# Compressed-branch score masking and shift in the attention mixer's vector-engine stream, split into two stages and rescheduled around the window masks

A Trainium2 kernel in raw Bass, reviewed for correctness before it was run.

## The reference

~~~python
import math
import jax, jax.numpy as jnp
from jax import lax
import numpy as np
D_MODEL = 1024
BATCH = 1
SEQ = 512
DEPTH = 2
N_EVEN = (DEPTH + 1) // 2
N_ODD = DEPTH // 2
ALPHA = (2.0 * DEPTH) ** 0.25
BETA = (8.0 * DEPTH) ** -0.25
LN_EPS = 1e-5
NEG_INF = -1e30
D_S5 = D_MODEL // 2
S5_GROUP = 16
S5_GROUPS = D_S5 // S5_GROUP
S5_STATE = 64
DT_MIN = 0.001
DT_MAX = 0.1
D_CONV = D_MODEL // 2
CONV_WIDTH = 31
EVEN_IN = D_S5 + 2 * D_CONV
HEAD_DIM = 64
N_HEADS = D_MODEL // HEAD_DIM
N_KV_HEADS = 4
GQA = N_HEADS // N_KV_HEADS
CMP_LEN = 32
CMP_STRIDE = 16
SEL_LEN = 64
N_SELECT = 16
WINDOW = 512
Q_BLOCK = 64
FORCE_BONUS = 1e4
ROPE_THETA = 10000.0
Q_WIDTH = N_HEADS * HEAD_DIM
KV_WIDTH = N_KV_HEADS * HEAD_DIM
GATE_WIDTH = 3 * N_HEADS
ODD_IN = Q_WIDTH + 6 * KV_WIDTH + GATE_WIDTH
N_EXPERTS = 64
TOP_K = 8
D_EXPERT = D_MODEL // 4
D_SHARED = D_MODEL // 4
ROUTE_SCALE = 2.5
EXPERT_BLOCK = 128
kernel_name = "s5_conformer_nsa_moe_hybrid"
def layer_norm(x, g, b):
    xf = x.astype(jnp.float32)
    mu = xf.mean(-1, keepdims=True)
    var = jnp.square(xf - mu).mean(-1, keepdims=True)
    return ((xf - mu) * lax.rsqrt(var + LN_EPS) * g + b).astype(x.dtype)
def rope(t, pos):
    half = HEAD_DIM // 2
    inv = ROPE_THETA ** (-jnp.arange(half, dtype=jnp.float32) / half)
    ang = pos.astype(jnp.float32)[:, None] * inv[None, :]
    cos, sin = jnp.cos(ang)[None, :, None, :], jnp.sin(ang)[None, :, None, :]
    t1, t2 = t[..., :half], t[..., half:]
    return jnp.concatenate([t1 * cos - t2 * sin, t1 * sin + t2 * cos], axis=-1).astype(t.dtype)
def masked_softmax(s, mask):
    p = jax.nn.softmax(jnp.where(mask, s.astype(jnp.float32), NEG_INF), axis=-1)
    return jnp.where(mask, p, 0.0)
def _complex_affine_combine(e1, e2):
    a1r, a1i, b1r, b1i = e1
    a2r, a2i, b2r, b2i = e2
    return (a2r * a1r - a2i * a1i,
            a2r * a1i + a2i * a1r,
            a2r * b1r - a2i * b1i + b2r,
            a2r * b1i + a2i * b1r + b2i)
def s5_branch(u, lam_re, lam_im, log_dt, b_re, b_im, c_re, c_im, d_skip, w_glu, b_glu):
    f32 = jnp.float32
    bsz, seq, _ = u.shape
    u = u.astype(f32).reshape(bsz, seq, S5_GROUPS, S5_GROUP)
    lam_re, lam_im = lam_re.astype(f32), lam_im.astype(f32)
    dt = jnp.exp(log_dt.astype(f32))[:, None]
    decay = jnp.exp(lam_re * dt)
    a_re, a_im = decay * jnp.cos(lam_im * dt), decay * jnp.sin(lam_im * dt)
    den = lam_re ** 2 + lam_im ** 2
    f_re = ((a_re - 1.0) * lam_re + a_im * lam_im) / den
    f_im = (a_im * lam_re - (a_re - 1.0) * lam_im) / den
    b_re, b_im = b_re.astype(f32), b_im.astype(f32)
    bb_re = f_re[..., None] * b_re - f_im[..., None] * b_im
    bb_im = f_re[..., None] * b_im + f_im[..., None] * b_re
    bu_re = jnp.einsum('blgh,gph->blgp', u, bb_re)
    bu_im = jnp.einsum('blgh,gph->blgp', u, bb_im)
    shp = bu_re.shape
    _, _, x_re, x_im = lax.associative_scan(
        _complex_affine_combine,
        (jnp.broadcast_to(a_re, shp), jnp.broadcast_to(a_im, shp), bu_re, bu_im), axis=1)
    y = (jnp.einsum('blgp,ghp->blgh', x_re, c_re.astype(f32))
         - jnp.einsum('blgp,ghp->blgh', x_im, c_im.astype(f32))
         + d_skip.astype(f32) * u)
    y = jax.nn.gelu(y.reshape(bsz, seq, D_S5))
    return y * jax.nn.sigmoid(y @ w_glu.astype(f32) + b_glu.astype(f32))
def conv_branch(v, cv_w, cv_b, ln_g, ln_b):
    val, gate = jnp.split(v, 2, axis=-1)
    h = val * jax.nn.sigmoid(gate)
    h = lax.conv_general_dilated(h, cv_w[:, None, :].astype(h.dtype), (1,), [(CONV_WIDTH - 1, 0)],
                                 dimension_numbers=('NWC', 'WIO', 'NWC'),
                                 feature_group_count=D_CONV) + cv_b
    return jax.nn.silu(layer_norm(h, ln_g, ln_b))
def even_mixer(x, w_in, b_in, lam_re, lam_im, log_dt, b_re, b_im, c_re, c_im, d_skip,
               w_glu, b_glu, cv_w, cv_b, cv_ln_g, cv_ln_b, w_out):
    h = x @ w_in + b_in
    y_a = s5_branch(h[..., :D_S5], lam_re, lam_im, log_dt, b_re, b_im, c_re, c_im,
                    d_skip, w_glu, b_glu).astype(x.dtype)
    y_b = conv_branch(h[..., D_S5:], cv_w, cv_b, cv_ln_g, cv_ln_b)
    return jnp.concatenate([y_a, y_b], axis=-1) @ w_out
def compress(t, w, pe):
    seq = t.shape[1]
    n_cmp = (seq - CMP_LEN) // CMP_STRIDE + 1
    idx = np.arange(n_cmp)[:, None] * CMP_STRIDE + np.arange(CMP_LEN)[None, :]
    tb = t[:, idx]
    return jnp.einsum('bnlhd,lde->bnhe', tb + pe[:, None, :], w)
def nsa_mixer(x, w_in, cmp_w_k, cmp_w_v, cmp_pe_k, cmp_pe_v, w_out):
    bsz, seq, _ = x.shape
    n_q = seq // Q_BLOCK
    n_cmp = (seq - CMP_LEN) // CMP_STRIDE + 1
    n_sb = seq // SEL_LEN
    n_sel = min(N_SELECT, n_sb)
    pos = jnp.arange(seq)
    sizes = [Q_WIDTH] + [KV_WIDTH] * 6 + [GATE_WIDTH]
    q, kc, vc, ks, vs, kw, vw, gl = jnp.split(x @ w_in, np.cumsum(sizes)[:-1].tolist(), axis=-1)
    kv = lambda t: t.reshape(bsz, seq, N_KV_HEADS, HEAD_DIM)
    q = rope(q.reshape(bsz, seq, N_HEADS, HEAD_DIM), pos) * (HEAD_DIM ** -0.5)
    kc, ks, kw = rope(kv(kc), pos), rope(kv(ks), pos), rope(kv(kw), pos)
    vc, vs, vw = kv(vc), kv(vs), kv(vw)
    gates = jax.nn.sigmoid(gl.astype(jnp.float32)).astype(x.dtype)
    k_cmp = compress(kc, cmp_w_k, cmp_pe_k)
    v_cmp = compress(vc, cmp_w_v, cmp_pe_v)
    cmp_end = jnp.arange(n_cmp) * CMP_STRIDE + CMP_LEN - 1
    c_start = np.arange(n_cmp) * CMP_STRIDE
    s_start = np.arange(n_sb) * SEL_LEN
    overlap = jnp.asarray(((c_start[:, None] < s_start[None, :] + SEL_LEN)
                           & (c_start[:, None] + CMP_LEN > s_start[None, :])).astype(np.float32))
    k_sb = ks.reshape(bsz, n_sb, SEL_LEN, N_KV_HEADS, HEAD_DIM).transpose(0, 3, 1, 2, 4)
    v_sb = vs.reshape(bsz, n_sb, SEL_LEN, N_KV_HEADS, HEAD_DIM).transpose(0, 3, 1, 2, 4)
    k_wp = jnp.pad(kw, ((0, 0), (WINDOW, 0), (0, 0), (0, 0)))
    v_wp = jnp.pad(vw, ((0, 0), (WINDOW, 0), (0, 0), (0, 0)))
    b_idx = jnp.arange(bsz)[:, None, None, None]
    h_idx = jnp.arange(N_KV_HEADS)[None, :, None, None]
    blk = jnp.arange(n_sb)
    sel_off = jnp.arange(SEL_LEN)
    win_off = jnp.arange(WINDOW + Q_BLOCK)
    def query_block(args):
        qb, gb, q0 = args
        t = q0 + jnp.arange(Q_BLOCK)
        p_c = masked_softmax(jnp.einsum('bqhgd,bnhd->bhgqn', qb, k_cmp),
                             cmp_end[None, :] <= t[:, None])
        o_c = jnp.einsum('bhgqn,bnhd->bqhgd', p_c.astype(qb.dtype), v_cmp)
        imp = jnp.einsum('bhgqn,ns->bhqs', p_c, overlap)
        cur = t // SEL_LEN
        allowed = blk[None, :] <= cur[:, None]
        forced = (blk[None, :] == 0) | (blk[None, :] == cur[:, None]) | (blk[None, :] == cur[:, None] - 1)
        score = jnp.where(allowed, imp + FORCE_BONUS * forced, -1.0)
        top, idx = lax.top_k(score, n_sel)
        k_sel = k_sb[b_idx, h_idx, idx].reshape(bsz, N_KV_HEADS, Q_BLOCK, n_sel * SEL_LEN, HEAD_DIM)
        v_sel = v_sb[b_idx, h_idx, idx].reshape(bsz, N_KV_HEADS, Q_BLOCK, n_sel * SEL_LEN, HEAD_DIM)
        kpos = (idx[..., None] * SEL_LEN + sel_off).reshape(bsz, N_KV_HEADS, Q_BLOCK, n_sel * SEL_LEN)
        m_s = jnp.repeat(top >= 0, SEL_LEN, axis=-1) & (kpos <= t[:, None])
        p_s = masked_softmax(jnp.einsum('bqhgd,bhqkd->bhgqk', qb, k_sel), m_s[:, :, None])
        o_s = jnp.einsum('bhgqk,bhqkd->bqhgd', p_s.astype(qb.dtype), v_sel)
        k_w = lax.dynamic_slice_in_dim(k_wp, q0, WINDOW + Q_BLOCK, axis=1)
        v_w = lax.dynamic_slice_in_dim(v_wp, q0, WINDOW + Q_BLOCK, axis=1)
        wpos = q0 - WINDOW + win_off
        dist = t[:, None] - wpos[None, :]
        m_w = (wpos[None, :] >= 0) & (dist >= 0) & (dist < WINDOW)
        p_w = masked_softmax(jnp.einsum('bqhgd,bkhd->bhgqk', qb, k_w), m_w)
        o_w = jnp.einsum('bhgqk,bkhd->bqhgd', p_w.astype(qb.dtype), v_w)
        return gb[..., 0:1] * o_c + gb[..., 1:2] * o_s + gb[..., 2:3] * o_w
    q_blocks = q.reshape(bsz, n_q, Q_BLOCK, N_KV_HEADS, GQA, HEAD_DIM).swapaxes(0, 1)
    g_blocks = gates.reshape(bsz, n_q, Q_BLOCK, N_KV_HEADS, GQA, 3).swapaxes(0, 1)
    starts = jnp.arange(n_q, dtype=jnp.int32) * Q_BLOCK
    o = lax.map(query_block, (q_blocks, g_blocks, starts))
    return o.swapaxes(0, 1).reshape(bsz, seq, Q_WIDTH) @ w_out
def moe(x, router_w, router_b, w_gate, w_up, w_down, s_gate, s_up, s_down):
    bsz, seq, d = x.shape
    n = bsz * seq
    xt = x.reshape(n, d)
    scores = jax.nn.sigmoid(xt.astype(jnp.float32) @ router_w.astype(jnp.float32))
    _, idx = lax.top_k(scores + router_b.astype(jnp.float32), TOP_K)
    gate = jnp.take_along_axis(scores, idx, axis=1)
    gate = gate / gate.sum(-1, keepdims=True) * ROUTE_SCALE
    n_assign = n * TOP_K
    flat_e = idx.reshape(-1)
    flat_tok = jnp.arange(n_assign, dtype=jnp.int32) // TOP_K
    order = jnp.argsort(flat_e)
    e_sorted = flat_e[order]
    counts = jnp.bincount(flat_e, length=N_EXPERTS)
    padded = (counts + EXPERT_BLOCK - 1) // EXPERT_BLOCK * EXPERT_BLOCK
    pad_end = jnp.cumsum(padded)
    pad_start = pad_end - padded
    start = jnp.cumsum(counts) - counts
    dest = pad_start[e_sorted] + jnp.arange(n_assign) - start[e_sorted]
    n_rows = -(-n_assign // EXPERT_BLOCK) * EXPERT_BLOCK + N_EXPERTS * EXPERT_BLOCK
    n_blk = n_rows // EXPERT_BLOCK
    row_tok = jnp.full((n_rows,), n, jnp.int32).at[dest].set(flat_tok[order])
    row_gate = jnp.zeros((n_rows,), jnp.float32).at[dest].set(gate.reshape(-1)[order]).astype(x.dtype)
    blk_exp = jnp.minimum(jnp.searchsorted(pad_end, jnp.arange(n_blk) * EXPERT_BLOCK, side='right'),
                          N_EXPERTS - 1)
    x_pad = jnp.concatenate([xt, jnp.zeros((1, d), xt.dtype)], axis=0)
    def expert_rows(args):
        tok, g, e = args
        xb = x_pad[tok]
        h = jax.nn.silu(xb @ w_gate[e]) * (xb @ w_up[e])
        return (h @ w_down[e]) * g[:, None]
    y_rows = lax.map(expert_rows, (row_tok.reshape(n_blk, EXPERT_BLOCK),
                                   row_gate.reshape(n_blk, EXPERT_BLOCK), blk_exp))
    routed = jnp.zeros((n + 1, d), x.dtype).at[row_tok].add(y_rows.reshape(n_rows, d))[:n]
    shared = (jax.nn.silu(xt @ s_gate) * (xt @ s_up)) @ s_down
    return (routed + shared).reshape(bsz, seq, d)
def setup_inputs(seed: int = 0) -> dict:
    key = jax.random.key(seed)
    keys = iter(jax.random.split(key, 48))
    f32 = jnp.float32
    nrm = lambda shape, scale: jax.random.normal(next(keys), shape, f32) * scale
    NE, NO, G, P, HC = N_EVEN, N_ODD, S5_GROUPS, S5_STATE, S5_GROUP
    d_mix = D_S5 + D_CONV
    return {
        "x": nrm((BATCH, SEQ, D_MODEL), 1.0),
        "ev_w_in": nrm((NE, D_MODEL, EVEN_IN), D_MODEL ** -0.5),
        "ev_b_in": nrm((NE, EVEN_IN), 0.02),
        "s5_lam_re": -0.5 + nrm((NE, G, P), 0.01),
        "s5_lam_im": math.pi * jnp.arange(P, dtype=f32) + nrm((NE, G, P), 0.01),
        "s5_log_dt": jax.random.uniform(next(keys), (NE, G), f32, math.log(DT_MIN), math.log(DT_MAX)),
        "s5_b_re": nrm((NE, G, P, HC), (2.0 * HC) ** -0.5),
        "s5_b_im": nrm((NE, G, P, HC), (2.0 * HC) ** -0.5),
        "s5_c_re": nrm((NE, G, HC, P), P ** -0.5),
        "s5_c_im": nrm((NE, G, HC, P), P ** -0.5),
        "s5_d": nrm((NE, G, HC), 1.0),
        "s5_w_glu": nrm((NE, D_S5, D_S5), D_S5 ** -0.5),
        "s5_b_glu": nrm((NE, D_S5), 0.02),
        "cv_w": nrm((NE, CONV_WIDTH, D_CONV), CONV_WIDTH ** -0.5),
        "cv_b": nrm((NE, D_CONV), 0.02),
        "cv_ln_g": 1.0 + nrm((NE, D_CONV), 0.02),
        "cv_ln_b": nrm((NE, D_CONV), 0.02),
        "ev_w_out": nrm((NE, d_mix, D_MODEL), d_mix ** -0.5 * BETA),
        "od_w_in": nrm((NO, D_MODEL, ODD_IN), D_MODEL ** -0.5),
        "cmp_w_k": nrm((NO, CMP_LEN, HEAD_DIM, HEAD_DIM), (CMP_LEN * HEAD_DIM) ** -0.5),
        "cmp_w_v": nrm((NO, CMP_LEN, HEAD_DIM, HEAD_DIM), (CMP_LEN * HEAD_DIM) ** -0.5),
        "cmp_pe_k": nrm((NO, CMP_LEN, HEAD_DIM), 0.1),
        "cmp_pe_v": nrm((NO, CMP_LEN, HEAD_DIM), 0.1),
        "od_w_out": nrm((NO, Q_WIDTH, D_MODEL), Q_WIDTH ** -0.5 * BETA),
        "ln1_g": 1.0 + nrm((DEPTH, D_MODEL), 0.02),
        "ln1_b": nrm((DEPTH, D_MODEL), 0.02),
        "ln2_g": 1.0 + nrm((DEPTH, D_MODEL), 0.02),
        "ln2_b": nrm((DEPTH, D_MODEL), 0.02),
        "router_w": nrm((DEPTH, D_MODEL, N_EXPERTS), D_MODEL ** -0.5),
        "router_b": nrm((DEPTH, N_EXPERTS), 0.01),
        "ex_w_gate": nrm((DEPTH, N_EXPERTS, D_MODEL, D_EXPERT), D_MODEL ** -0.5),
        "ex_w_up": nrm((DEPTH, N_EXPERTS, D_MODEL, D_EXPERT), D_MODEL ** -0.5),
        "ex_w_down": nrm((DEPTH, N_EXPERTS, D_EXPERT, D_MODEL), D_EXPERT ** -0.5 * BETA),
        "sh_w_gate": nrm((DEPTH, D_MODEL, D_SHARED), D_MODEL ** -0.5),
        "sh_w_up": nrm((DEPTH, D_MODEL, D_SHARED), D_MODEL ** -0.5),
        "sh_w_down": nrm((DEPTH, D_SHARED, D_MODEL), D_SHARED ** -0.5 * BETA),
    }
def reference(x, ev_w_in, ev_b_in, s5_lam_re, s5_lam_im, s5_log_dt, s5_b_re, s5_b_im, s5_c_re,
              s5_c_im, s5_d, s5_w_glu, s5_b_glu, cv_w, cv_b, cv_ln_g, cv_ln_b, ev_w_out,
              od_w_in, cmp_w_k, cmp_w_v, cmp_pe_k, cmp_pe_v, od_w_out,
              ln1_g, ln1_b, ln2_g, ln2_b, router_w, router_b, ex_w_gate, ex_w_up, ex_w_down,
              sh_w_gate, sh_w_up, sh_w_down):
    h = x
    for layer in range(DEPTH):
        i = layer // 2
        if layer % 2 == 0:
            mix = even_mixer(h, ev_w_in[i], ev_b_in[i], s5_lam_re[i], s5_lam_im[i], s5_log_dt[i],
                             s5_b_re[i], s5_b_im[i], s5_c_re[i], s5_c_im[i], s5_d[i],
                             s5_w_glu[i], s5_b_glu[i], cv_w[i], cv_b[i], cv_ln_g[i], cv_ln_b[i],
                             ev_w_out[i])
        else:
            mix = nsa_mixer(h, od_w_in[i], cmp_w_k[i], cmp_w_v[i], cmp_pe_k[i], cmp_pe_v[i],
                            od_w_out[i])
        h = layer_norm(ALPHA * h + mix, ln1_g[layer], ln1_b[layer])
        ffn = moe(h, router_w[layer], router_b[layer], ex_w_gate[layer], ex_w_up[layer],
                  ex_w_down[layer], sh_w_gate[layer], sh_w_up[layer], sh_w_down[layer])
        h = layer_norm(ALPHA * h + ffn, ln2_g[layer], ln2_b[layer])
    return h
_drawn_inputs = setup_inputs
def setup_inputs(seed=0):
    import zlib
    import numpy as np
    out = dict(_drawn_inputs(seed))
    spreads = {}
    factors = {'ev_b_in': 3.154,
     's5_lam_re': 200.0,
     's5_b_glu': 8.0,
     'cv_ln_g': 3.087,
     'cv_ln_b': 3.298,
     'cmp_pe_k': 200.0,
     's5_lam_im': 29.152,
     's5_log_dt': 30.576,
     's5_b_re': 31.976,
     's5_b_im': 31.312,
     's5_c_re': 28.112,
     's5_c_im': 37.472}
    for name, (base, spread) in spreads.items():
        noise = np.random.default_rng([zlib.crc32(name.encode()), seed]).standard_normal(out[name].shape)
        drawn = base * np.exp(spread * noise) if base else spread * noise
        out[name] = __import__('jax').numpy.asarray(drawn.astype(out[name].dtype))
    for name, factor in factors.items():
        out[name] = (out[name] * factor).astype(out[name].dtype)
    return out
~~~

## The kernel before

This version passed the check below.

Parts that the change does not touch are left out, as marked.

~~~python
from contextlib import ExitStack
import numpy as np
from concourse import mybir
from concourse.bass import IndirectOffsetOnAxis, ds
BF16 = mybir.dt.bfloat16
F32, F32R, U32, I32 = mybir.dt.float32, mybir.dt.float32r, mybir.dt.uint32, mybir.dt.int32
ALU, ACT, AX = mybir.AluOpType, mybir.ActivationFunctionType, mybir.AxisListType
class Names:
    pass
P = 128
SEQ, D, NT = 512, 1024, 4
KC = D // P
E, TOPK, DE = 64, 8, 256
HC = DE // P
ALPHA, EPS, ROUTE_SCALE = 4.0 ** 0.25, 1e-5, 2.5
HP = P // 2
STEPS, SLOTS = 3, 4
MIN_ROUNDS, MAX_ROUNDS = SEQ * TOPK // P // SLOTS, 32
NBT = 1 + SLOTS * (MAX_ROUNDS - 1) + 2
NBP = NBT + 2
FIRST = 0
NLIST = 10
TABLES = 5
class Part:
# ... lines 25 to 34 left out
    def sb(self, name, shape, dtype=F32):
        return self.stack.enter_context(self.nc.sbuf_tensor(f"{self.name}_{name}", shape, dtype))
    def ps(self, name, shape, dtype=F32):
        return self.stack.enter_context(self.nc.psum_tensor(f"{self.name}_{name}", shape, dtype))
    def sem(self, name):
        self.sems.append(self.nc.alloc_semaphore(f"{self.name}_{name}"))
# ... lines 41 to 58 left out
def moe_layer(nc, g, w, layer, out=None):
    with Part(nc, f"moe{layer}") as s:
# ... lines 61 to 121 left out
        ON_DVE, EARLY = (4, 4, 4, 5), 3
# ... lines 123 to 874 left out
HD, NH, NKV, WIN_ROWS = 64, 16, 4, 31
NCMP, CSTRIDE, CLEN = (SEQ - 32) // 16 + 1, 16, 32
def constant_table():
# ... lines 878 to 883 left out
    parts = {
        "ident": np.eye(P), "upto": p[:, None] <= p[None, :], "ones": np.ones((P, P)), "negones": -np.ones((P, P)),
        "rowno": np.repeat(p[:, None], P, 1), "slotno": np.repeat(p[None, :] + 1, P, 0),
        "thresholds": np.where((p == FIRST)[:, None], np.tile(np.concatenate([[-1.0], np.arange(1, 4) * P]), 2)[None, :],
# ... lines 888 to 904 left out
def load_constants(nc, g, const_dram, where):
    cs = nc.alloc_sbuf_tensor("const_sb", [P, const_dram.shape[1]], F32)
    g.c = {k: cs[:, a:b] for k, (a, b) in where.items()}
    g.const_sb = cs
def make_wide(nc, g):
    g.wide = nc.alloc_sbuf_tensor("wide", [P, KC, D], F32)
    g.wide_landed = nc.alloc_semaphore("wide_landed")
# ... lines 912 to 957 left out
TAPS, CT, PLAIN = 31, 4, 1
PAIRED = CT - PLAIN
NJ = G * NS // P
LC = P // GS
NCH = SEQ // LC
NPAIR = (TAPS + 1) // 2
QJ = NJ // 4
ROUND = 1.5 * 2.0 ** 23
TURN_HI, TURN_LO = 6.28125, 6.283185307179586 - 6.28125
TWO_PI = 6.283185
COLS = {}
# ... lines 969 to 972 left out
NCOLS = COLS["ident2"][1]
def even_layout(w):
# ... lines 975 to 978 left out
    parts = [col(w["ev_b_in"][0]), col(w["s5_b_glu"][0]), col(w["cv_b"][0]), col(w["cv_ln_g"][0]), col(w["cv_ln_b"][0]),
# ... lines 980 to 983 left out
             across(np.arange(LC + 1)), across(LC * np.arange(NCH)), np.tile(np.eye(HP, dtype=np.float32), (2, 1))]
# ... lines 985 to 1268 left out
def s5_and_conv(nc, g, e, yT):
    with Part(nc, "s5") as s:
        HALF = NJ // 2
# ... lines 1272 to 1498 left out
QCOL, KC_COL, VC_COL, KS_COL, VS_COL, KW_COL, VW_COL, GL_COL, ODD_IN = 0, 1024, 1280, 1536, 1792, 2048, 2304, 2560, 2608
SCALE = HD ** -0.5
def odd_layout(w):
# ... lines 1502 to 1504 left out
    tables = np.concatenate([np.tile(w[k][0].T, (2, 1)) for k in ("cmp_pe_k", "cmp_pe_v")], axis=1)
    return np.ascontiguousarray(win), wout, np.ascontiguousarray(tables)
def odd_mixer(nc, g, w, yT):
    units = 8 * NT
    with Part(nc, "odd") as s:
# ... lines 1510 to 1552 left out
        NR = len(roped_tiles)
# ... lines 1554 to 1556 left out
        def host(d):
            return max(d - 1, 0) * NT
        def hosted(n):
            return [d for d in range(8) if host(d) == n]
        def c_before(n):
# ... lines 1562 to 1604 left out
        def _(pe):
            def scores(n, out, key, done):
# ... lines 1607 to 1610 left out
                                   a.kT[key][rows, pair, 0:(i + 1) * P], start=True, stop=True)
                if out is bSel:
                    for c, d in enumerate(hosted(n)):
                        pair, j, _ = where(NT * d)
                        for i in range(NT):
                            for half in range(2):
                                rows = slice(64 * half, 64 * half + 64)
                                mm = pe.matmul(out[:, half, (c + 1) * P + 32 * i:(c + 1) * P + 32 * i + 32],
                                               a.qT[rows, NU * pair + j, i * P:(i + 1) * P], a.kcmp[rows, pair, :],
                                               start=True, stop=True)
                mm.then_inc(done, 1)
            def sel_scores(n):
                if n:
                    pe.wait_ge(masked, 4 * n - 2)
                    pe.wait_ge(c_masked, c_before(n - 1))
                scores(n, bSel, "ks", sel_done)
            def win_scores(n):
                if n:
                    pe.wait_ge(masked, 4 * n)
                scores(n, bWin, "kw", win_done)
            def turns(n, hb):
                i, turn = where(n)[2], turn_of[n, hb]
                pe.wait_ge(scaled, 4 * n + hb + 1)
                if turn >= 2:
                    wait_evac(pe, turn - 2)
                else:
                    pe.wait_ge(v_ready, NT)
                for k in range(i + 1):
                    mm = pe.transpose(bT[turn % 2][:, k * P:(k + 1) * P], prob[n % 5][:, hb, k * P:(k + 1) * P], g.c["ident"])
                mm.then_inc(t_done, 1)
            def compressed_turns(d):
                turn = turn_of["c", d]
                pe.wait_ge(c_scaled, d + 1)
                wait_evac(pe, turn - 2)
                for i in range(NT):
                    mm = pe.transpose(bT[turn % 2][0:64, i * P:(i + 1) * P], cp[d % 2][:, i].rearrange("p h n -> p (h n)"), g.c["ident"])
                mm.then_inc(t_done, 1)
            def values(n):
                pair, j, i = where(n)
                d = n // NT
                if n % NT == 0:
                    wait_evac(pe, turn_of["c", d])
                    if d >= 2:
                        pe.wait_ge(o_copied, d - 1)
                    else:
                        pe.wait_ge(vcmp_ready, 1)
                    pe.matmul(bO[d % 2][:, :], a.vcmp[:, pair, :], cpT[d % 2][:, :], start=True, stop=False)
                for hb in range(4):
                    wait_evac(pe, turn_of[n, hb])
                for k in range(i + 1):
                    for b in range(2):
                        for half in range(2):
                            rows = slice(64 * half, 64 * half + 64)
                            dims = slice(P * pair + 64 * half, P * pair + 64 * half + 64)
                            mm = pe.matmul(bO[d % 2][rows, i * P:(i + 1) * P], a.v[:, k, b, dims],
                                           pT[n % 2][:, 2 * b + half, k * P:(k + 1) * P],
                                           start=False, stop=(n % NT == NT - 1 and k == i and b == 1))
                mm.then_inc(pv_done, 1)
            def token_values(i):
                if i == 1:
                    pe.wait_ge(vc_ready, NP2)
                elif i == 2:
                    pe.wait_ge(cmp_ready, 3)
                elif i == 3:
                    pe.wait_ge(v_ready, 2)
                selected, near = value_banks[i]
                for k in range(KC):
                    pe.matmul(selected[:, 0:256], g.xT[:, k, i * P:(i + 1) * P], win[:, k, VS_COL - KC_COL:KW_COL - KC_COL],
                              start=(k == 0), stop=(k == KC - 1))
                    mm = pe.matmul(near[:, 0:256 + 3 * NH], g.xT[:, k, i * P:(i + 1) * P], win[:, k, VW_COL - KC_COL:ODD_IN - KC_COL],
                                   start=(k == 0), stop=(k == KC - 1))
                mm.then_inc(v_done, 1)
            pe.wait_ge(g.wide_landed, in_weights)
            for n in range(NR):
                cols, _ = roped_tiles[n]
                if n >= 2 * NU:
                    pe.wait_ge(landed[0 if n < 2 * NU + NP2 else 1], 16)
                if n >= 2:
                    pe.wait_ge(raw_ready, n - 1)
                for k in range(KC):
                    mm = pe.matmul(bO[n % 2][:, :], cols[:, k], g.xT[:, k, :], start=(k == 0), stop=(k == KC - 1))
                mm.then_inc(done, 1)
            for u in range(NP2):
                for k in range(KC):
                    mm = pe.matmul(bT[u][:, :], win[:, k, VC_COL - KC_COL + P * u:VC_COL - KC_COL + P * u + P], g.xT[:, k, :],
                                   start=(k == 0), stop=(k == KC - 1))
                mm.then_inc(v_done, 1)
            token_values(0)
            for k in range(2):
                pe.wait_ge(cw_landed[k], 32)
            pe.wait_ge(pe_landed, 32)
            pe.wait_ge(cleared, 4)
            pe.wait_ge(roped, 2 * NU + NP2)
            pe.wait_ge(vc_ready, NP2)
            pe.wait_ge(raw_ready, NR)
            for n in range(CLEN):
                for k, name in enumerate(("kc", "vc")):
                    for half in range(2):
                        rows, outs = slice(64 * half, 64 * half + 64), slice(64 * (half ^ k), 64 * (half ^ k) + 64)
                        mm = pe.matmul(bO[k][outs, 0:(NP2 + 1) * NCMP], a.cw[k][rows, n, :],
                                       a.kT[name][rows, :, n:n + CSTRIDE * (NCMP - 1) + 1:CSTRIDE],
                                       start=(n == 0), stop=(n == CLEN - 1))
            mm.then_inc(cmp_done, 1)
            token_values(1)
            pe.wait_ge(roped, NR)
            pe.wait_ge(v_ready, 1)
            pe.wait_ge(cmp_ready, 1)
            sel_scores(0)
            win_scores(0)
            token_values(2)
            sel_scores(1)
            win_scores(1)
            token_values(3)
            pe.wait_ge(v_ready, 3)
            for u in range(NP2):
                mm = pe.transpose(bO[0][0:64, u * P:(u + 1) * P], vT[:, u, :], g.c["ident"])
            mm.then_inc(vt_done, 1)
            for k in range(1, units + 4):
                if k + 1 < units:
                    sel_scores(k + 1)
                if 3 <= k <= units + 2:
                    turns(k - 3, 0)
                    turns(k - 3, 1)
                    for d in c_turns(k):
                        compressed_turns(d)
                if k + 1 < units:
                    win_scores(k + 1)
                if 3 <= k <= units + 2:
                    turns(k - 3, 2)
                    turns(k - 3, 3)
                if k >= 4:
                    values(k - 4)
        def take_turn(eng, copy, n, hb):
            turn, width = turn_of[n, hb], (where(n)[2] + 1) * P
            eng.wait_ge(t_done, turn + 1)
            if n >= 2 and hb < 2:
                eng.wait_ge(pv_done, n - 1)
            return copy(pT[n % 2][:, hb, 0:width], bT[turn % 2][:, 0:width])
        @block.scalar
        def _(act):
            copy = lambda out, in_: act.activation(out, in_, ACT.Copy)
            def exponentials(k, hbs):
                for hb in hbs:
                    width = (where(k)[2] + 1) * P
                    act.wait_ge(masked, 4 * k + hb + 1)
                    if k >= 2 and hb == 0:
                        act.wait_ge(coef_ready, k - 1)
                    act.activation(prob[k % 5][:, hb, 0:width], prob[k % 5][:, hb, 0:width], ACT.Exp, scale=-1.0,
                                   bias=low[k % 2][:, hb:hb + 1], accum_out=total[k % 2][:, hb:hb + 1]).then_inc(exp_ready, 1)
            def take_values(i):
                act.wait_ge(v_done, NP2 + i + 1)
                selected, near = value_banks[i]
                act.activation(a.v[:, i, 0], selected[:, 0:256], ACT.Copy)
                act.activation(a.v[:, i, 1], near[:, 0:256], ACT.Copy)
                act.activation(a.gates[:, i], near[:, 256:256 + 3 * NH], ACT.Sigmoid).then_inc(v_ready, 1)
            for n in range(NR):
                act.wait_ge(done, n + 1)
                if n >= 2:
                    act.wait_ge(turned_ready, n - 1)
                act.activation(raw[:, n % 2, :], bO[n % 2][:, :], ACT.Copy, scale=-SCALE if n < 2 * NU else 1.0).then_inc(raw_ready, 1)
            for u in range(NP2):
                act.wait_ge(v_done, u + 1)
                act.activation(a.kT["vc"][:, u, :], bT[u][:, :], ACT.Copy).then_inc(vc_ready, 1)
            for k in range(units + 6):
                if k < 2:
                    for i in ((0, 1), (2,))[k]:
                        take_values(i)
                elif k == 2:
                    take_values(3)
                turned = 4 <= k <= units + 3
                if turned:
                    take_turn(act, copy, k - 4, 0).then_inc(evac_a, 1)
                if k < units:
                    exponentials(k, (0, 1))
                if turned:
                    for d in c_turns(k - 1):
                        turn = turn_of["c", d]
                        act.wait_ge(t_done, turn + 1)
                        if d >= 2:
                            act.wait_ge(pv_done, NT * (d - 2) + 1)
                        copy(cpT[d % 2][:, :], bT[turn % 2][0:64, :]).then_inc(evac_a, 1)
                    take_turn(act, copy, k - 4, 2).then_inc(evac_a, 1)
                if k < units:
                    exponentials(k, (2, 3))
                    for d in hosted(k):
                        act.wait_ge(c_shifted, d + 1)
                        flat = cp[d % 2][:].rearrange("p i h n -> p (i h n)")
                        act.activation(flat, flat, ACT.Exp, scale=-1.0).then_inc(c_exp, 1)
                if k >= 9 and k % NT == 1:
                    d = k // NT - 2
                    pair, j, _ = where(NT * d)
                    act.wait_ge(pv_done, NT * d + NT)
                    copy(yT[:, NU * pair + j, :], bO[d % 2][:, :]).then_inc(o_copied, 1)
        @block.vector
        def _(dve):
            def mask(n, hb):
                i, width = where(n)[2], (where(n)[2] + 1) * P
                bank, half = (bSel, bWin)[hb // 2], hb % 2
                dve.tensor_tensor_reduce(prob[n % 5][:, hb, 0:width], bank[:, half, 0:width], g.c["causal"][:, (NT - 1 - i) * P:NT * P],
                                         1.0, 3e38, ALU.add, ALU.min, low[n % 2][:, hb:hb + 1]).then_inc(masked, 1)
            def compressed_low(d, c):
                if d >= 2:
                    dve.wait_ge(t_done, turn_of["c", d - 2] + 1)
                dve.tensor_tensor(cp[d % 2][:].rearrange("p i h n -> p h i n"),
                                  bSel[:, :, (c + 1) * P:(c + 2) * P].rearrange("p h (i n) -> p h i n", n=32),
                                  g.c["cmpmask"].rearrange("p (i n) -> p i n", n=32).unsqueeze(1).to_broadcast([P, 2, NT, 32]),
                                  ALU.add).then_inc(c_masked, 1)
                dve.wait_ge(c_masked, d + 1)
                dve.tensor_reduce(clow[:], cp[d % 2][:], AX.X, ALU.min).then_inc(c_low, 1)
                dve.wait_ge(c_low, d + 1)
                dve.tensor_tensor(cp[d % 2][:], cp[d % 2][:], clow[:].unsqueeze(3).to_broadcast([P, NT, 2, 32]),
                                  ALU.subtract).then_inc(c_shifted, 1)
            def compressed_scale(d):
                pair, j, _ = where(NT * d)
                dve.wait_ge(c_exp, d + 1)
                dve.tensor_reduce(csum[:], cp[d % 2][:], AX.X, ALU.add).then_inc(c_sum, 1)
                dve.wait_ge(c_sum, d + 1)
                dve.reciprocal(cinv[:], csum[:]).then_inc(c_inv, 1)
                dve.wait_ge(c_inv, d + 1)
                dve.tensor_tensor(ccoef[:], cinv[:], gates[:, :, pair, :, j, 0], ALU.mult).then_inc(c_coef, 1)
                dve.wait_ge(c_coef, d + 1)
                dve.tensor_tensor(cp[d % 2][:], cp[d % 2][:], ccoef[:].unsqueeze(3).to_broadcast([P, NT, 2, 32]),
                                  ALU.mult).then_inc(c_scaled, 1)
            def coefficients(n):
                pair, j, i = where(n)
                dve.wait_ge(exp_ready, 4 * n + 4)
                if n:
                    dve.wait_ge(coef_ready, n)
                dve.reciprocal(inv[:], total[n % 2][:]).then_inc(inv_ready, 1)
                dve.wait_ge(inv_ready, n + 1)
                if n >= 3:
                    dve.wait_ge(scaled, 4 * n - 8)
                dve.tensor_tensor(coef[n % 3][:].rearrange("p (b a) -> p b a", a=2), inv[:].rearrange("p (b a) -> p b a", a=2),
                                  gates[:, i, pair, :, j, 1:3].rearrange("p a b -> p b a"), ALU.mult).then_inc(coef_ready, 1)
            for n in range(NR):
                dve.wait_ge(raw_ready, n + 1)
                if n >= 2:
                    dve.wait_ge(roped, n - 1)
                dve.tensor_tensor(turned[:, n % 2, 0, :], raw[:, n % 2, :], g.c["cos"], ALU.mult)
                for q in range(0, P, HD // 2):
                    b = q ^ (HD // 2)
                    last = dve.tensor_tensor(turned[b:b + HD // 2, n % 2, 1, :], raw[q:q + HD // 2, n % 2, :],
                                             g.c["sin"][q:q + HD // 2, :], ALU.mult)
                last.then_inc(turned_ready, 1)
            dve.wait_ge(cmp_done, 1)
            for k in range(2):
                dve.tensor_copy(shift[:, k:k + 1], bO[k][:, NP2 * NCMP:NP2 * NCMP + 1]).then_inc(shift_ready, 1)
            dve.wait_ge(shift_ready, 2)
            dve.wait_ge(cleared, 4)
            for k, rows, out in ((0, slice(0, P), a.kcmp[:, :, 0:NCMP]), (1, slice(64, P), vT[0:64, :, 0:NCMP]),
                                 (1, slice(0, 64), vT[64:P, :, 32:32 + NCMP])):
                dve.tensor_scalar(out, bO[k][rows, 0:NP2 * NCMP].rearrange("p (u n) -> p u n", u=NP2),
                                  shift[rows, k:k + 1], None, ALU.add).then_inc(cmp_ready, 1)
            dve.wait_ge(v_ready, 1)
            first = a.gates[:, 0, :].rearrange("p (h b) -> p h b", b=3)[:, :, 0]
            dve.tensor_scalar(first, first, g.c["anycmp"], None, ALU.mult).then_inc(gate_ready, 1)
            dve.wait_ge(gate_ready, 1)
            dve.wait_ge(roped, NR)
            for k in range(units + 4):
                if k < units:
                    dve.wait_ge(sel_done, k + 1)
                    if k == 3:
                        dve.wait_ge(v_done, NP2 + NT)
                    if k >= 5:
                        dve.wait_ge(t_done, turn_of[k - 5, 3] + 1)
                    if k >= 2:
                        dve.wait_ge(exp_ready, 4 * k - 4)
                    mask(k, 0)
                    mask(k, 1)
                    for c, d in enumerate(hosted(k)):
                        compressed_low(d, c)
                if 4 <= k <= units + 3:
                    take_turn(dve, dve.tensor_copy, k - 4, 1).then_inc(evac_v, 1)
                if k < units:
                    dve.wait_ge(win_done, k + 1)
                    mask(k, 2)
                    mask(k, 3)
                if 1 <= k <= units:
                    coefficients(k - 1)
                    if k == 1:
                        dve.wait_ge(v_ready, NT)
                    for d in hosted(k - 1):
                        compressed_scale(d)
                    if k == 1:
                        dve.wait_ge(vt_done, 1)
                        dve.tensor_copy(a.vcmp[:].rearrange("n u d -> n (u d)"), bO[0][0:64, 0:NP2 * P]).then_inc(vcmp_ready, 1)
                if k >= 4:
                    take_turn(dve, dve.tensor_copy, k - 4, 3).then_inc(evac_v, 1)
def expert_layout(w):
    layers, experts = w["ex_w_gate"].shape[:2]
    parts = [w[k].reshape(layers, experts, P, -1) for k in ("ex_w_gate", "ex_w_up", "ex_w_down")]
    return np.ascontiguousarray(np.concatenate(parts, axis=3))
def program(nc, w, out, where):
    g = Names()
    g.h_dram = [nc.dram_tensor(f"h{layer}", (SEQ, D), F32, kind="Internal").ap() for layer in range(2)]
    g.y_dram = [nc.dram_tensor(f"y{layer}", (SEQ * TOPK, D), F32, kind="Internal").ap() for layer in range(2)]
    g.u_dram, g.y_s5_dram = (nc.dram_tensor(k, (DS5, LC, NCH), F32, kind="Internal").ap() for k in ("u_s5", "y_s5"))
    load_constants(nc, g, w["const_table"], where)
    g.x = nc.alloc_sbuf_tensor("x_sb", [P, NT, D], F32)
    g.xT = nc.alloc_sbuf_tensor("xT", [P, KC, SEQ], F32)
    make_wide(nc, g)
    g.ident_loaded, g.consts_loaded, g.x_loaded = (nc.alloc_semaphore(k) for k in ("ident_loaded", "consts_loaded", "x_loaded"))
    even_mixer(nc, g, w, g.xT)
    moe_layer(nc, g, w, 0)
    odd_mixer(nc, g, w, g.xT)
    moe_layer(nc, g, w, 1, out[0])
AS_THEY_ARE = ["x", "ev_w_in", "s5_w_glu", "ev_w_out", "cmp_w_k", "cmp_w_v", "ln1_g", "ln1_b", "ln2_g", "ln2_b", "router_w",
               "router_b", "sh_w_gate", "sh_w_up", "sh_w_down"]
def kernel(**inputs):
    import concourse.bacc as bacc
    from concourse.bass_utils import run_bass_kernel_spmd
    w = {k: np.asarray(v) for k, v in inputs.items()}
    arrays = {k: np.ascontiguousarray(w[k]) for k in AS_THEY_ARE}
    arrays["const_table"], where = constant_table()
    arrays["ex_weights"] = expert_layout(w)
    arrays["columns"], arrays["b_states"], arrays["c_states"] = even_layout(w)
    arrays["od_w_in_heads"], arrays["od_w_out_heads"], arrays["pe_columns"] = odd_layout(w)
    nc = bacc.Bacc("TRN2", target_bir_lowering=False, num_devices=1)
    ins = {k: nc.dram_tensor(f"in_{k}", v.shape, mybir.dt.from_np(v.dtype), kind="ExternalInput").ap() for k, v in arrays.items()}
    out = nc.dram_tensor("out", (1, SEQ, D), F32, kind="ExternalOutput").ap()
    program(nc, ins, out, where)
    r = run_bass_kernel_spmd(nc, [{f"in_{k}": v for k, v in arrays.items()}], core_ids=[0])
    return r.results[0]["out"]
~~~

## The change

The vector engine's handling of the compressed scores is split in two. `compressed_mask` copies the masked scores out of `bSel` into `cp` right after the selection masks, so PE gets its PSUM columns back early. `compressed_shift`, which finds the row minimum and subtracts it, now runs after the two window masks. The window masks that ScalarE needs for `exponentials(k, (2, 3))` are therefore no longer held up by the compressed reduction, whose result ScalarE uses only after those exponentials.

~~~diff
--- before.py
+++ after.py
@@ -1807,15 +1807,16 @@
                 i, width = where(n)[2], (where(n)[2] + 1) * P
                 bank, half = (bSel, bWin)[hb // 2], hb % 2
                 dve.tensor_tensor_reduce(prob[n % 5][:, hb, 0:width], bank[:, half, 0:width], g.c["causal"][:, (NT - 1 - i) * P:NT * P],
                                          1.0, 3e38, ALU.add, ALU.min, low[n % 2][:, hb:hb + 1]).then_inc(masked, 1)
-            def compressed_low(d, c):
+            def compressed_mask(d, c):
                 if d >= 2:
                     dve.wait_ge(t_done, turn_of["c", d - 2] + 1)
                 dve.tensor_tensor(cp[d % 2][:].rearrange("p i h n -> p h i n"),
                                   bSel[:, :, (c + 1) * P:(c + 2) * P].rearrange("p h (i n) -> p h i n", n=32),
                                   g.c["cmpmask"].rearrange("p (i n) -> p i n", n=32).unsqueeze(1).to_broadcast([P, 2, NT, 32]),
                                   ALU.add).then_inc(c_masked, 1)
+            def compressed_shift(d):
                 dve.wait_ge(c_masked, d + 1)
                 dve.tensor_reduce(clow[:], cp[d % 2][:], AX.X, ALU.min).then_inc(c_low, 1)
                 dve.wait_ge(c_low, d + 1)
                 dve.tensor_tensor(cp[d % 2][:], cp[d % 2][:], clow[:].unsqueeze(3).to_broadcast([P, NT, 2, 32]),
@@ -1877,15 +1878,17 @@
                         dve.wait_ge(exp_ready, 4 * k - 4)
                     mask(k, 0)
                     mask(k, 1)
                     for c, d in enumerate(hosted(k)):
-                        compressed_low(d, c)
+                        compressed_mask(d, c)
                 if 4 <= k <= units + 3:
                     take_turn(dve, dve.tensor_copy, k - 4, 1).then_inc(evac_v, 1)
                 if k < units:
                     dve.wait_ge(win_done, k + 1)
                     mask(k, 2)
                     mask(k, 3)
+                    for d in hosted(k):
+                        compressed_shift(d)
                 if 1 <= k <= units:
                     coefficients(k - 1)
                     if k == 1:
                         dve.wait_ge(v_ready, NT)
~~~

## The check

The check is the build for the chip, then a run in the instruction-level simulator with its race detector on. The run must end, and the outputs must be finite and agree with the reference within bounds. The ways it can end:

A. it passes
B. a data race: two accesses to the same memory (SBUF, PSUM or DRAM) that nothing orders, a PSUM bank conflict among them
C. a semaphore race: a wait that different increments can meet, or an increment or clear that is not ordered with a wait and can change what the wait sees
D. deadlock or hang: instructions wait on each other for ever, whether the build finds the cycle, the simulator stops, or the run times out
E. NaN or inf turns up in an output or on the way
F. wrong values: finite, but they differ from the reference by more than the check allows
G. a read of memory that was never written or still holds another tile's data, or an access out of bounds
H. the build refuses the kernel: no space, an operand or instruction that the hardware rules do not allow, or a check of the builder such as low-precision accumulation
I. the chip stops the program with an error

## The review, before the run

**Which trips are affected.** `host(d) = max(d - 1, 0) * NT` gives hosts 0, 0, 4, 8, 12, 16, 20 and 24. So `hosted(0)` is `[0, 1]`, and every later hosting trip holds a single `d`. Trip k = 0 is the only one that runs two compressed blocks back to back.

**PSUM `bSel`.** PE writes it and DVE reads it in `mask` and `compressed_mask`. `sel_scores(n)` still waits on `masked >= 4n-2` and `c_masked >= c_before(n-1)`. The `c_masked` increment stays on the PSUM-reading instruction. Safe.

**`masked` order.** The increments still run 0, 1, 2, 3 per trip, so ScalarE's `4 * k + hb + 1` is unchanged. Safe.

**`c_masked` counts.** Two increments may now precede the wait for 1. Both come from in-order DVE instructions, so value 1 still proves block 0 and value 2 block 1. Safe.

**`cp`.** Blocks 0 and 1 use `cp[0]` and `cp[1]`. The reduction waits on `c_masked` and the in-place subtraction waits on `c_low`. ScalarE waits on `c_shifted >= d + 1`. Reuse for d >= 2 keeps its `t_done` wait in `compressed_mask`. Safe.

**Deadlock.** The shift now sits behind `win_done >= k + 1`. `win_scores(k)` needs `masked >= 4k` and the PE work before it. `compressed_scale(d)` already ran one trip later, behind `win_done >= host + 2`, so the new dependency is weaker than an existing one. ScalarE asks for `c_shifted` only after `exponentials(k, (2, 3))`, whose masks now come earlier. No cycle found.

**`clow`, the place that deserves the least trust.** It is a single buffer, `clow[:]`, with no `d % 2` index.

Old order at k = 0:
- mask 0, wait `c_masked` 1, reduce 0, wait `c_low` 1, subtract 0
- mask 1, wait `c_masked` 2, reduce 1

Mask 1 was issued after subtract 0 on the same in-order engine. The wait for `c_masked` 2 therefore also proved that subtract 0 had finished reading `clow` before reduce 1 overwrote it.

New order at k = 0:
- mask 0, mask 1, window masks 2 and 3
- wait `c_masked` 1, reduce 0, wait `c_low` 1, subtract 0 (increments `c_shifted` to 1)
- wait `c_masked` 2, reduce 1

That last wait is met by mask 1, which now comes before subtract 0. It says nothing about subtract 0. The `c_low` wait covers only reduce 0, and DVE never waits on `c_shifted`. So subtract 0 reads `clow` and reduce 1 writes it with no completion wait between them.

**Whether same-engine order is enough.** The Trainium skill's page "VectorE: DVE Perf Modes" says the drain between DVE operations is not a data-visibility fence. Its measurements are of read-after-write, so they do not settle write-after-read.

The kernel itself is better evidence. `coefficients` has `if n: dve.wait_ge(coef_ready, n)` before `reciprocal(inv[:], ...)`. Its only use is to stop the next reciprocal overwriting `inv` while the previous multiply reads it, which is the same hazard on the same engine. In `compressed_scale`, reuse of `csum`, `cinv` and `ccoef` is covered by waits on `c_inv`, `c_coef` and the next `c_sum`. No unguarded DVE write-after-read appears in the visible code. A detector that tracks completion through semaphores would report the `clow` pair.

**d >= 2.** Mask d is issued trips after subtract d-1, so the wait for `c_masked` d+1 covers the reuse. Only the 0 to 1 step is exposed.

**Values.** Arithmetic, shapes, dtypes and layouts are unchanged, and nothing is read before it is written. If same-engine overlap is not reported, the results should match.

A 23%, B 71%, C 2%, D 2%, E 0%, F 1%, G 0%, H 1%, I 0%.

Forecast: B

## The result

The version failed with a data race.

~~~text
RaceCondition: Single-core race (core 0)
WRITE(odd_clow) without proper synchronization with prior op READ(odd_clow) which is DVE instruction #901, but this WRITE is only synchronized with DVE instructions through #900.
Prior Instruction I-6401 : DVE TensorTensor wait:S[odd_c_low]>=1 out=[dt.float32@odd_cprob0_set:[[256, 128], [1, 256]]] in=[dt.float32@odd_cprob0_set:[[256, 128], [1, 256]], dt.float32@odd_clow_set:[[8, 128], [1, 8], [0, 32]]] op=AluOpType.subtract  update:S[odd_c_shifted]++1
Current Instruction I-6403 : DVE TensorReduce wait:S[odd_c_masked]>=2 out=[dt.float32@odd_clow_set:[[8, 128], [1, 8]]] in=[dt.float32@odd_cprob1_set:[[256, 128], [32, 8], [1, 32]]] op=AluOpType.min axis=AxisListType.X  update:S[odd_c_low]++1
~~~

## The repair

A later version passed the same check. Against the failing version:

~~~diff
--- before.py
+++ after.py
@@ -1810,18 +1810,20 @@
                                          1.0, 3e38, ALU.add, ALU.min, low[n % 2][:, hb:hb + 1]).then_inc(masked, 1)
             def compressed_mask(d, c):
                 if d >= 2:
                     dve.wait_ge(t_done, turn_of["c", d - 2] + 1)
                 dve.tensor_tensor(cp[d % 2][:].rearrange("p i h n -> p h i n"),
                                   bSel[:, :, (c + 1) * P:(c + 2) * P].rearrange("p h (i n) -> p h i n", n=32),
                                   g.c["cmpmask"].rearrange("p (i n) -> p i n", n=32).unsqueeze(1).to_broadcast([P, 2, NT, 32]),
                                   ALU.add).then_inc(c_masked, 1)
             def compressed_shift(d):
+                if d:
+                    dve.wait_ge(c_shifted, d)
                 dve.wait_ge(c_masked, d + 1)
                 dve.tensor_reduce(clow[:], cp[d % 2][:], AX.X, ALU.min).then_inc(c_low, 1)
                 dve.wait_ge(c_low, d + 1)
                 dve.tensor_tensor(cp[d % 2][:], cp[d % 2][:], clow[:].unsqueeze(3).to_broadcast([P, NT, 2, 32]),
                                   ALU.subtract).then_inc(c_shifted, 1)
             def compressed_scale(d):
                 pair, j, _ = where(NT * d)
                 dve.wait_ge(c_exp, d + 1)
                 dve.tensor_reduce(csum[:], cp[d % 2][:], AX.X, ALU.add).then_inc(c_sum, 1)
~~~

## Why

**The fault.** `clow` is one buffer, `clow[:]`, used for every `d`. In `compressed_shift(d)`, `dve.tensor_reduce(clow[:], cp[d % 2][:], AX.X, ALU.min)` writes it. The `ALU.subtract` below then reads it through `clow[:].unsqueeze(3).to_broadcast([P, NT, 2, 32])`. Before reduce `d + 1` overwrites `clow`, something must show that subtract `d` has finished.

**Where two blocks meet.** `host(d)` is `max(d - 1, 0) * NT`, which is 0 for both d = 0 and d = 1. So `hosted(0)` is `[0, 1]`, and trip k = 0 runs two blocks one after the other.

**Before the change.** `compressed_low` ran mask 0, reduce 0, subtract 0, mask 1, reduce 1 on DVE. Reduce 1 followed `dve.wait_ge(c_masked, d + 1)`, here `c_masked >= 2`. The second increment came from mask 1, issued after subtract 0 on the same in-order engine. The wait therefore also vouched for subtract 0. No line named `clow` as its purpose; the protection came from the position of the mask. That version passed.

**After the change.** Both masks run first, then the window masks, then:
1. wait `c_masked >= 1`, reduce 0
2. wait `c_low >= 1`, subtract 0, which increments `c_shifted`
3. wait `c_masked >= 2`, reduce 1

Mask 1 now precedes reduce 0, so the wait in step 3 vouches only for work up to mask 1. The latest completion that DVE has waited for is reduce 0, through `c_low >= 1`. Nothing waits for subtract 0 before reduce 1 writes `clow`.

**The message.** The prior instruction is a subtract with `wait:S[odd_c_low]>=1`, so d = 0. The current one is a min reduction with `wait:S[odd_c_masked]>=2`, so d = 1. Both fall in trip k = 0. The tool numbers the subtract #901 and says the write is synchronized only through #900. If these numbers follow issue order without gaps, #900 is reduce 0, which agrees with the `c_low` wait.

**The repair.** It adds `if d:` and `dve.wait_ge(c_shifted, d)` at the top of `compressed_shift`. Only the subtracts increment `c_shifted` in the printed code, once each and in order. For d = 1 the value 1 can come only from subtract 0, so reduce 1 is now ordered after the read of `clow` has completed. This is a true ordering edge, so it cures the race and does not merely silence the check.

The wait cannot close a cycle. The increment it needs comes from an earlier instruction in DVE's own stream, and that instruction does not depend on the wait.

For d >= 2 the new wait adds no ordering that was missing. Mask d is issued in a later trip than subtract d - 1, so `c_masked >= d + 1` already covers it. The repair has no other lines, and it keeps the split and the later position of the shift.

**Not settled.** The result shown is this race and no comparison of values, so it does not show whether the failing version's numbers would have been right. Giving `clow` two slots by `d % 2` would also separate reduce 1 from subtract 0 (not run).

## On a chip

Nothing shown settles whether the overlap would do harm on a chip. The Trainium skill's page "VectorE: DVE Perf Modes" reports stale data between consecutive Vector instructions without a semaphore, but its cases are reads after writes. Here a later write follows an earlier read on the same in-order engine, and no measurement of that order is given.

## The review in hindsight

The review named the buffer and the pair of instructions that the tool reported, and the trip in which they fall. The deciding step was to ask which instruction meets each wait in the new order: "That last wait is met by mask 1, which now comes before subtract 0. It says nothing about subtract 0." Working out `hosted(0)` as `[0, 1]` showed the only trip where this matters.

It then had to judge whether same-engine program order is enough for a write after a read. It argued that it is not, chiefly from the kernel's own `dve.wait_ge(coef_ready, n)` ahead of the reciprocal into `inv`, a wait for which it found no other use. The tool's message confirmed that reading. The run shows no real flaw in the review.

## What to carry to other kernels

When a function is split and its halves are moved apart, list for each wait which instruction meets it before and after the move. A wait may also have been ordering a buffer that it does not name, only because its producer stood late in the same engine's stream. Check single-slot scratch buffers in the trips that run the moved half more than once. Program order on one engine did not satisfy this race detector for a write after a read; a wait on the reader's own increment did.
